# PEER gate-matrix construction for the second token half: bf16 one-hot operands, a three-part gate split and accumulating matmuls

A Trainium2 kernel in Tile, reviewed for correctness before it was run.

## The reference

~~~python
import math
import jax, jax.numpy as jnp
from jax import lax
import numpy as np
D_MODEL = 1024
BATCH = 1
SEQ = 256
DEPTH = 4
N_MIXERS = 3
N_HEADS = 16
HEAD_DIM = 64
BLOCK = 128
SWA_KV_HEADS = 2
SWA_WINDOW = 128
DIL_PATTERNS = ((128, 1), (512, 4), (2048, 16))
MLA_Q_RANK = 256
MLA_KV_RANK = 128
MLA_NOPE = 64
MLA_ROPE = 32
MLA_V = 64
ROPE_THETA = 10000.0
REL_BUCKETS = 32
REL_MAX_DIST = 2048
PEER_HEADS = 8
PEER_KEYS = 128
PEER_EXPERTS = PEER_KEYS * PEER_KEYS
PEER_DKEY = 256
PEER_TOPK = 16
PEER_CHUNK = 128
DN_ALPHA = (2 * DEPTH) ** 0.25
DN_BETA = (8 * DEPTH) ** -0.25
LN_EPS = 1e-5
RMS_EPS = 1e-6
NEG = -1e30
N_SWA = (DEPTH + 2) // 3
N_DIL = (DEPTH + 1) // 3
N_MLA = DEPTH // 3
kernel_name = "hybrid_swa_dilated_mla_peer_deepnorm"
f32 = jnp.float32
def layer_norm(x, g, b):
    xf = x.astype(f32)
    mu = xf.mean(-1, keepdims=True)
    var = jnp.square(xf - mu).mean(-1, keepdims=True)
    return ((xf - mu) * lax.rsqrt(var + LN_EPS) * g + b).astype(x.dtype)
def rms_norm(x, g):
    xf = x.astype(f32)
    return (xf * lax.rsqrt(jnp.square(xf).mean(-1, keepdims=True) + RMS_EPS) * g).astype(x.dtype)
def rel_bucket(dist):
    max_exact = REL_BUCKETS // 2
    n = jnp.maximum(dist, 0)
    nf = jnp.maximum(n, 1).astype(f32)
    large = max_exact + (jnp.log(nf / max_exact) / math.log(REL_MAX_DIST / max_exact)
                         * (REL_BUCKETS - max_exact)).astype(jnp.int32)
    large = jnp.minimum(large, REL_BUCKETS - 1)
    return jnp.where(n < max_exact, n, large)
def banded_attention(q, k, v, rel_bias, max_dist, dilation):
    b, hk, g, L, dh = q.shape
    nb = L // BLOCK
    qb = q.reshape(b, hk, g, nb, BLOCK, dh)
    def band(t):
        tb = t.reshape(b, hk, nb, BLOCK, t.shape[-1])
        prev = jnp.concatenate([jnp.zeros_like(tb[:, :, :1]), tb[:, :, :-1]], axis=2)
        return jnp.concatenate([prev, tb], axis=3)
    kb, vb = band(k), band(v)
    s = jnp.einsum('bhgnqd,bhnkd->bhgnqk', qb, kb).astype(f32) * (dh ** -0.5)
    qi = jnp.arange(BLOCK)[:, None]
    kj = jnp.arange(2 * BLOCK)[None, :]
    dist = BLOCK + qi - kj
    bias = rel_bias[rel_bucket(dist * dilation)].astype(f32)
    bias = jnp.moveaxis(bias, -1, 0).reshape(hk, g, BLOCK, 2 * BLOCK)
    valid = ((dist >= 0) & (dist <= max_dist))[None] & \
        ((jnp.arange(nb)[:, None, None] > 0) | (kj >= BLOCK)[None])
    s = jnp.where(valid, s + bias[:, :, None], NEG)
    m = s.max(-1, keepdims=True)
    p = jnp.exp(s - m)
    l = p.sum(-1, keepdims=True)
    o = jnp.einsum('bhgnqk,bhnkd->bhgnqd', p, vb) / l
    lse = (m + jnp.log(l))[..., 0]
    return o.reshape(b, hk, g, L, dh), lse.reshape(b, hk, g, L)
def swa_mixer(x, w_in, sinks, w_out, rel_bias):
    b, s, _ = x.shape
    grp = N_HEADS // SWA_KV_HEADS
    q, k, v = jnp.split(x @ w_in, [N_HEADS * HEAD_DIM, (N_HEADS + SWA_KV_HEADS) * HEAD_DIM], axis=-1)
    q = q.reshape(b, s, SWA_KV_HEADS, grp, HEAD_DIM).transpose(0, 2, 3, 1, 4)
    k = k.reshape(b, s, SWA_KV_HEADS, HEAD_DIM).transpose(0, 2, 1, 3)
    v = v.reshape(b, s, SWA_KV_HEADS, HEAD_DIM).transpose(0, 2, 1, 3)
    o, lse = banded_attention(q, k, v, rel_bias, SWA_WINDOW - 1, 1)
    sink = sinks.astype(f32).reshape(SWA_KV_HEADS, grp)[None, :, :, None]
    o = o * jax.nn.sigmoid(lse - sink)[..., None]
    o = o.transpose(0, 3, 1, 2, 4).reshape(b, s, N_HEADS * HEAD_DIM).astype(x.dtype)
    return o @ w_out
def dilated_mixer(x, w_in, w_out, rel_bias):
    b, s, _ = x.shape
    n_pat = len(DIL_PATTERNS)
    proj = (x @ w_in).reshape(b, s, n_pat, 3, N_HEADS, HEAD_DIM)
    outs, lses = [], []
    for gi, (window, dil) in enumerate(DIL_PATTERNS):
        seg = dil * BLOCK
        sp = -(-s // seg) * seg
        t = jnp.pad(proj[:, :, gi], ((0, 0), (0, sp - s), (0, 0), (0, 0), (0, 0)))
        m_len = sp // dil
        t = t.reshape(b, m_len, dil, 3, N_HEADS, HEAD_DIM).transpose(3, 0, 2, 4, 1, 5)
        t = t.reshape(3, b * dil, N_HEADS, m_len, HEAD_DIM)
        o, lse = banded_attention(t[0][:, :, None], t[1], t[2], rel_bias, window // dil, dil)
        o = o[:, :, 0].reshape(b, dil, N_HEADS, m_len, HEAD_DIM).transpose(0, 3, 1, 2, 4)
        o = o.reshape(b, sp, N_HEADS, HEAD_DIM)[:, :s]
        lse = lse[:, :, 0].reshape(b, dil, N_HEADS, m_len).transpose(0, 3, 1, 2).reshape(b, sp, N_HEADS)[:, :s]
        outs.append(o)
        lses.append(lse)
    o = jnp.stack(outs, 0)
    wts = jax.nn.softmax(jnp.stack(lses, 0), axis=0)
    o = (wts[..., None] * o).sum(0).reshape(b, s, N_HEADS * HEAD_DIM).astype(x.dtype)
    return o @ w_out
def rope(t, pos):
    half = t.shape[-1] // 2
    freq = ROPE_THETA ** (-jnp.arange(half, dtype=f32) / half)
    ang = pos[:, None].astype(f32) * freq[None, :]
    cos, sin = jnp.cos(ang), jnp.sin(ang)
    tf = t.astype(f32)
    t1, t2 = tf[..., :half], tf[..., half:]
    return jnp.concatenate([t1 * cos - t2 * sin, t1 * sin + t2 * cos], -1).astype(t.dtype)
def mla_mixer(x, w_in, q_norm, w_uq, kv_norm, w_ukv, w_out):
    b, s, _ = x.shape
    c_q, c_kv, k_r = jnp.split(x @ w_in, [MLA_Q_RANK, MLA_Q_RANK + MLA_KV_RANK], axis=-1)
    q = (rms_norm(c_q, q_norm) @ w_uq).reshape(b, s, N_HEADS, MLA_NOPE + MLA_ROPE).transpose(0, 2, 1, 3)
    kv = (rms_norm(c_kv, kv_norm) @ w_ukv).reshape(b, s, N_HEADS, MLA_NOPE + MLA_V).transpose(0, 2, 1, 3)
    pos = jnp.arange(s)
    q = jnp.concatenate([q[..., :MLA_NOPE], rope(q[..., MLA_NOPE:], pos)], -1)
    k_r = rope(k_r[:, None], pos)
    k = jnp.concatenate([kv[..., :MLA_NOPE], jnp.broadcast_to(k_r, (b, N_HEADS, s, MLA_ROPE))], -1)
    v = kv[..., MLA_NOPE:]
    scale = (MLA_NOPE + MLA_ROPE) ** -0.5
    nb = s // BLOCK
    qb = q.reshape(b, N_HEADS, nb, BLOCK, MLA_NOPE + MLA_ROPE).transpose(2, 0, 1, 3, 4)
    def query_block(args):
        qblk, n = args
        sc = jnp.einsum('bhqd,bhkd->bhqk', qblk, k).astype(f32) * scale
        qpos = n * BLOCK + jnp.arange(BLOCK)
        sc = jnp.where(pos[None, :] <= qpos[:, None], sc, NEG)
        return jnp.einsum('bhqk,bhkd->bhqd', jax.nn.softmax(sc, axis=-1), v)
    o = lax.map(query_block, (qb, jnp.arange(nb)))
    o = o.transpose(1, 0, 3, 2, 4).reshape(b, s, N_HEADS * MLA_V).astype(x.dtype)
    return o @ w_out
def peer(x, w_q, keys, u, v):
    b, s, d = x.shape
    t = x.reshape(b * s, d)
    n_tok = b * s
    q = (t @ w_q).reshape(n_tok, PEER_HEADS, 2, PEER_DKEY // 2)
    sc = jnp.einsum('thpd,hpkd->thpk', q, keys).astype(f32)
    s_top, i_top = lax.top_k(sc, PEER_TOPK)
    cand = s_top[:, :, 0, :, None] + s_top[:, :, 1, None, :]
    cand_idx = i_top[:, :, 0, :, None] * PEER_KEYS + i_top[:, :, 1, None, :]
    best, sel = lax.top_k(cand.reshape(n_tok, PEER_HEADS, PEER_TOPK * PEER_TOPK), PEER_TOPK)
    idx = jnp.take_along_axis(cand_idx.reshape(n_tok, PEER_HEADS, -1), sel, axis=-1)
    gate = jax.nn.softmax(best, axis=-1)
    nc = n_tok // PEER_CHUNK
    hk = PEER_HEADS * PEER_TOPK
    def token_chunk(args):
        tc, ic, gc = args
        ue = jnp.take(u, ic, axis=0)
        ve = jnp.take(v, ic, axis=0)
        h = jax.nn.gelu(jnp.einsum('cd,ced->ce', tc, ue).astype(f32), approximate=False)
        return jnp.einsum('ce,ced->cd', gc * h, ve)
    y = lax.map(token_chunk, (t.reshape(nc, PEER_CHUNK, d), idx.reshape(nc, PEER_CHUNK, hk),
                              gate.reshape(nc, PEER_CHUNK, hk)))
    return y.reshape(b, s, d).astype(x.dtype)
def setup_inputs(seed: int = 0) -> dict:
    key = jax.random.key(seed)
    ks = iter(jax.random.split(key, 32))
    D = D_MODEL
    def nrm(shape, scale):
        return jax.random.normal(next(ks), shape, f32) * scale
    x = nrm((BATCH, SEQ, D), 1.0)
    rel_bias = nrm((REL_BUCKETS, N_HEADS), 0.5)
    ln_g = 1.0 + nrm((DEPTH, 2, D), 0.02)
    ln_b = nrm((DEPTH, 2, D), 0.02)
    swa_w_in = nrm((N_SWA, D, (N_HEADS + 2 * SWA_KV_HEADS) * HEAD_DIM), D ** -0.5)
    swa_sinks = nrm((N_SWA, N_HEADS), 1.0)
    swa_w_out = nrm((N_SWA, N_HEADS * HEAD_DIM, D), DN_BETA * (N_HEADS * HEAD_DIM) ** -0.5)
    dil_w_in = nrm((N_DIL, D, len(DIL_PATTERNS) * 3 * N_HEADS * HEAD_DIM), D ** -0.5)
    dil_w_out = nrm((N_DIL, N_HEADS * HEAD_DIM, D), DN_BETA * (N_HEADS * HEAD_DIM) ** -0.5)
    mla_w_in = nrm((N_MLA, D, MLA_Q_RANK + MLA_KV_RANK + MLA_ROPE), D ** -0.5)
    mla_q_norm = 1.0 + nrm((N_MLA, MLA_Q_RANK), 0.02)
    mla_w_uq = nrm((N_MLA, MLA_Q_RANK, N_HEADS * (MLA_NOPE + MLA_ROPE)), MLA_Q_RANK ** -0.5)
    mla_kv_norm = 1.0 + nrm((N_MLA, MLA_KV_RANK), 0.02)
    mla_w_ukv = nrm((N_MLA, MLA_KV_RANK, N_HEADS * (MLA_NOPE + MLA_V)), MLA_KV_RANK ** -0.5)
    mla_w_out = nrm((N_MLA, N_HEADS * MLA_V, D), DN_BETA * (N_HEADS * MLA_V) ** -0.5)
    peer_w_q = nrm((DEPTH, D, PEER_HEADS * PEER_DKEY), D ** -0.5)
    peer_keys = nrm((DEPTH, PEER_HEADS, 2, PEER_KEYS, PEER_DKEY // 2), (PEER_DKEY // 2) ** -0.5)
    peer_u = nrm((DEPTH, PEER_EXPERTS, D), D ** -0.5)
    peer_v = nrm((DEPTH, PEER_EXPERTS, D), DN_BETA * PEER_HEADS ** -0.5)
    return {"x": x, "rel_bias": rel_bias, "ln_g": ln_g, "ln_b": ln_b,
            "swa_w_in": swa_w_in, "swa_sinks": swa_sinks, "swa_w_out": swa_w_out,
            "dil_w_in": dil_w_in, "dil_w_out": dil_w_out,
            "mla_w_in": mla_w_in, "mla_q_norm": mla_q_norm, "mla_w_uq": mla_w_uq,
            "mla_kv_norm": mla_kv_norm, "mla_w_ukv": mla_w_ukv, "mla_w_out": mla_w_out,
            "peer_w_q": peer_w_q, "peer_keys": peer_keys, "peer_u": peer_u, "peer_v": peer_v}
def reference(x, rel_bias, ln_g, ln_b, swa_w_in, swa_sinks, swa_w_out, dil_w_in, dil_w_out,
              mla_w_in, mla_q_norm, mla_w_uq, mla_kv_norm, mla_w_ukv, mla_w_out,
              peer_w_q, peer_keys, peer_u, peer_v):
    for i in range(DEPTH):
        kind, j = i % N_MIXERS, i // N_MIXERS
        if kind == 0:
            y = swa_mixer(x, swa_w_in[j], swa_sinks[j], swa_w_out[j], rel_bias)
        elif kind == 1:
            y = dilated_mixer(x, dil_w_in[j], dil_w_out[j], rel_bias)
        else:
            y = mla_mixer(x, mla_w_in[j], mla_q_norm[j], mla_w_uq[j], mla_kv_norm[j],
                          mla_w_ukv[j], mla_w_out[j])
        x = layer_norm(DN_ALPHA * x + y, ln_g[i, 0], ln_b[i, 0])
        y = peer(x, peer_w_q[i], peer_keys[i], peer_u[i], peer_v[i])
        x = layer_norm(DN_ALPHA * x + y, ln_g[i, 1], ln_b[i, 1])
    return x
_drawn_inputs = setup_inputs
def setup_inputs(seed=0):
    import zlib
    import numpy as np
    out = dict(_drawn_inputs(seed))
    spreads = {}
    factors = {'swa_sinks': 6.069, 'mla_q_norm': 8.0, 'mla_kv_norm': 8.0}
    for name, (base, spread) in spreads.items():
        noise = np.random.default_rng([zlib.crc32(name.encode()), seed]).standard_normal(out[name].shape)
        drawn = base * np.exp(spread * noise) if base else spread * noise
        out[name] = __import__('jax').numpy.asarray(drawn.astype(out[name].dtype))
    for name, factor in factors.items():
        out[name] = (out[name] * factor).astype(out[name].dtype)
    return out
~~~

## The kernel before

This version passed the check below.

Parts that the change does not touch are left out, as marked.

~~~python
import math
import numpy as np
import concourse.bacc as bacc
import concourse.bass as bass
import concourse.tile as tile
from concourse import mybir
from concourse.bass import IndirectOffsetOnAxis
from concourse.bass_utils import run_bass_kernel_spmd
F32 = mybir.dt.float32
F32R = mybir.dt.float32r
BF = mybir.dt.bfloat16
I32 = mybir.dt.int32
U32 = mybir.dt.uint32
AF = mybir.ActivationFunctionType
OP = mybir.AluOpType
AX = mybir.AxisListType
PSUM = bass.MemoryType.PSUM
DRAM = bass.MemoryType.DRAM
T = 256
D = 1024
DEPTH = 4
NH = 16
HD = 64
ALPHA = (2 * DEPTH) ** 0.25
LN_EPS = 1e-5
RMS_EPS = 1e-6
NEG = -1e30
LOW = -3.3e38
RW = 383
OFFS = [sum(16 // (c + 1) for c in range(a)) for a in range(16)]
NCAND = 50
RAWBUFS = 3
SPLITAHEAD = 2
TAIL = 4
YTAIL = 5
ET = mybir.EngineType
ORDERED = {ET.PE, ET.DVE, ET.Activation, ET.SP}
class Kernel:
# ... lines 39 to 63 left out
    def _load(self):
# ... lines 65 to 67 left out
        r = self.stream.tile([128, 1024], F32, name="raw", bufs=RAWBUFS)
# ... lines 69 to 71 left out
    def _split(self, dst=None):
        nc, i = self.nc, self.n_split
        r, w = self.raw.pop(i)
        if dst is None:
            dst = [self.stream.tile([128, 1024], F32R, name=nm, bufs=4) for nm in ("hi", "lo")]
# ... lines 77 to 90 left out
    def next_gates(self, i):
        self.clear(999)
        self.gates.append(self.dram.tile([128 * 128 * 128, 1], F32, name=f"gates{i}"))
# ... lines 94 to 129 left out
    def small(self, shape=(128, 512), dt=F32):
        return self.ps.tile(list(shape), dt, name="sm", bufs=2)
    def hps(self):
        t = self.ps.tile([128, 512], F32, name="hp", bufs=2)
        return t[:, :T]
    def psy(self):
        return [[self.ps.tile([128, 512], F32, name=f"y{2 * t + b}", bufs=1) for b in range(2)] for t in range(2)]
    def asmall(self):
# ... lines 138 to 141 left out
        if self.y_free:
            return self.ps.tile([128, 512], F32, name=f"y{k}", bufs=1)
        return self.ps.tile([128, 512], F32, name="hp", bufs=2)
    def norm_stats(self, t, y):
        nc = self.nc
        xt = self.x[:, t, :]
        st = self.misc.tile([128, 16], F32, name="lnst", bufs=2)
# ... lines 149 to 175 left out
    def new_z(self):
        self.zh = self.stream.tile([128, 8, T], F32R, name="zh", bufs=1)
        self.zl = self.stream.tile([128, 8, T], F32R, name="zl", bufs=1)
# ... lines 179 to 186 left out
    def turn_hi(self, t, ps, diag=None):
        nc = self.nc
        todo = []
        for q, p in enumerate(ps):
            for k in range(4):
                o, i = p[:, k * 128:k * 128 + 128], self.x[:, t, (4 * q + k) * 128:(4 * q + k + 1) * 128]
                if diag is not None:
                    nc.tensor.matmul(o, i, diag, start=False, stop=True, skip_group_check=True)
                else:
                    nc.tensor.transpose(o, i, self.ident)
            o = (slice(None), slice(4 * q, 4 * q + 4), slice(t * 128, t * 128 + 128))
            p = p.rearrange("p (k c) -> p k c", k=4)
# ... lines 199 to 204 left out
    def sum_norm(self, w, first, last, ln, turn=True, begin=True):
# ... lines 206 to 224 left out
        if turn:
            self.new_z()
            todo = self.turn_hi(0, [self.ps.tile([128, 512], F32, name=f"y{q}", bufs=1) for q in range(2)])
# ... lines 228 to 235 left out
        diag = self.misc.tile([128, T], F32, name="gtmp", bufs=2)[:, 0:128]
# ... lines 237 to 240 left out
        self.norm_end(1, st[1], b)
    def carve(self, *shape, dt=F32):
        n = 1
        for s in shape:
            n *= s
        if dt == BF:
            n //= 2
        o = self.w_off
# ... lines 249 to 251 left out
        if dt != F32:
            v = v.bitcast(dt)
        if len(shape) > 1:
            names = "abcd"[:len(shape)]
            v = v.rearrange("p (" + " ".join(names) + ") -> p " + " ".join(names),
                            **{c: s for c, s in zip(names[1:], shape[1:])})
        return v
    def ring(self, n, *shape, dt=F32):
        return [self.carve(*shape, dt=dt) for _ in range(n)]
    def attn_scores(self, terms):
        ps = [self.asmall() for _ in range(2)]
        n = len(terms[0])
        k0 = 128 * self.turned
        for o, q0, ks in ((0, 128, slice(0, 256)), (256, 0, slice(k0, k0 + 128))):
            for i in range(n):
                for e in range(2):
                    qT, kT, r = terms[e][i]
                    self.nc.tensor.matmul(ps[e][:, o:o + ks.stop - ks.start], qT[r, q0:q0 + 128], kT[r, ks],
                                          start=(i == 0), stop=(i == n - 1), skip_group_check=True)
        return ps
    def attn_bias(self, p, bias, scale, pt, nm):
        nc = self.nc
        nc.vector.tensor_tensor_reduce(pt[:, 0:256], p[:, 0:256], bias[:, 0:256], -scale, 3e38,
                                       OP.add, OP.min, nm[1])
        b = 128 * (1 - self.turned)
        nc.vector.tensor_tensor_reduce(pt[:, 256:384], p[:, 256:384], bias[:, b:b + 128], -scale, 3e38,
                                       OP.add, OP.min, nm[0])
    def attn_exp(self, pt, nm, l):
        nc = self.nc
        nc.scalar.activation(pt[:, 0:256], pt[:, 0:256], AF.Exp, bias=nm[1], scale=-1.0, accum_out=l[1])
        nc.scalar.activation(pt[:, 256:384], pt[:, 256:384], AF.Exp, bias=nm[0], scale=-1.0, accum_out=l[0])
    def attn_norm(self, pt, r):
        nc = self.nc
        nc.vector.tensor_scalar(pt[:, 0:256], pt[:, 0:256], r[1], None, op0=OP.mult)
        nc.vector.tensor_scalar(pt[:, 256:384], pt[:, 256:384], r[0], None, op0=OP.mult)
    def attn_trans(self, pt, ptT):
        nc = self.nc
        p = self.asmall()
        for k, c in enumerate((2, 1, 0) if self.turned else (2, 0, 1)):
            nc.tensor.transpose(p[:, 128 * k:128 * k + 128], pt[:, 128 * c:128 * c + 128], self.ident)
        nc.vector.tensor_copy(ptT, p[:, 0:384])
    def attn_pv(self, o, v, ptT, first, last):
        for e, t in ((0, 0), (1, 0), (1, 1), (0, 1)):
            r, a = slice(64 * e, 64 * e + 64), 128 * t
            self.nc.tensor.matmul(o[r, a:256], v[:, t ^ self.turned, r], ptT[e][:, 2 * a:256 + a], start=first and t == 0,
                                  stop=last and t == 1, skip_group_check=True)
    def out_begin(self, ost):
        self.new_z()
# ... lines 300 to 320 left out
    def out_end(self):
        self.out_splits(8)
        while self.n_out < 8 - TAIL:
            self.out_chunk()
        self.y_free = True
        w = []
        for c in range(8 - TAIL, 8):
            if c == 7:
                self.split_to(self.n_use, [self.misc.tile([128, 1024], F32R, name="wk", bufs=2) for _ in range(2)])
            w.append(self.nxt(max(min(SPLITAHEAD, 6 - c), 0)) + (self.zh[:, c, :], self.zl[:, c, :]))
        self.sum_norm(w, False, True, self.ln_slice(1), turn="mix" not in self.dbg)
    def vtrans(self, vT, v):
        p = self.small()
        for s in range(2):
            self.nc.tensor.transpose(p[:, s * 128:s * 128 + 128], vT[:, s * 128:s * 128 + 128], self.ident)
        self.nc.vector.tensor_copy(v, p[:, 0:256].rearrange("p (s c) -> p s c", s=2))
    @staticmethod
    def r8(hl):
        return [z.rearrange("p (k c) -> p k c", c=128) for z in hl]
    def xproj(self, dst, turned=False):
        if self.begun is not None:
# ... lines 342 to 345 left out
            for k in range(8):
                self.nc.tensor.matmul(ps, hi[:, k, :], self.zl[:, k, :], start=False, stop=k == 7,
                                      skip_group_check=True)
        else:
            ps = self.hps()
# ... lines 351 to 353 left out
    def xpart(self, ps, hi, lo, t):
        ts = slice(128 * t, 128 * t + 128)
        for p, w in enumerate((hi, lo)):
            for k in range(8):
                self.nc.tensor.matmul(ps[:, ts], w[:, k, :], self.zh[:, k, ts], start=t + p + k == 0, stop=False,
                                      skip_group_check=True)
    def xbegin(self):
        hi, lo = self.r8(self.nxt(0))
# ... lines 362 to 364 left out
    def otile(self, c):
        return self.ps.tile([128, 512], F32, name=f"y{2 + c % 2}", bufs=1) if self.y_free else self.hps()
# ... lines 367 to 376 left out
    def a_trans(self, it):
        for e in range(2):
            self.attn_trans(it["pt"][e], it["ptT"][e])
    def a_pv(self, it, o, first=True, last=True):
        self.attn_pv(o, it["v"], it["ptT"], first, last)
    def pipeline(self, items, gains, ost, before, first=lambda c: None, after=lambda c: None):
# ... lines 383 to 410 left out
    def swa(self, j):
# ... lines 412 to 421 left out
        sinks = self.a["sinks"]
        nc.sync.dma_start(sk, bass.AP(tensor=sinks.tensor, offset=sinks.offset + 16 * j, ap=[[0, 128], [1, 16]]))
        self.xproj(kT, True)
        self.xproj(vT, True)
        self.vtrans(vT, v)
        bias = self.aux[:, 0:4096].rearrange("p (h s) -> p h s", h=16)
        def sink(c, s):
            sv = s.rearrange("p a (e t) -> p a e t", e=2)
            skc = sk[:, 2 * c:2 * c + 2][:, :, None].to_broadcast([128, 2, 2])
            nc.vector.tensor_add(sv[:, 2], sv[:, 0], skc)
            nc.vector.tensor_scalar(s[:, 2], s[:, 2], 88.0, None, op0=OP.min)
            nc.scalar.activation(s[:, 3], s[:, 2], AF.Exp)
        def gains(it):
            s = it["s"]
            nc.vector.tensor_add(s[:, 4], s[:, 3], s[:, 1])
            nc.vector.reciprocal(s[:, 5], s[:, 4])
        items = [dict(c=c, heads=(c, c + 8), s=st[c % 2], ix=[(0, 1), (2, 3)], pt=pts[2 * (c % 2):][:2],
                      ptT=ptTs[2 * (c % 2):][:2], v=v, scale=HD ** -0.5, bias=lambda h: bias[:, h, :],
                      terms=lambda e, c=c: [(qTs[c], kT, slice(64 * e, 64 * e + 64))]) for c in range(8)]
        ahead = 1 if self.started else 2
        for c in range(ahead):
            self.xproj(qTs[c])
        if not self.started:
            first = self.layers[0]
            todo = self.to_mask
            self.load_biases(first, nc.sync, slice(2, 4))
            self.to_mask = todo
            self.load_norms(first - 1, nc.sync)
        def after(c):
            sink(c, st[c % 2])
        def before(c):
            if ahead <= c + 1 < 8:
                self.xproj(qTs[c + 1])
            if c == 5 and not self.started:
                self.started = True
        if not self.started:
            self.mask_biases(2)
        self.pipeline(items, gains, ost, before, lambda c: self.mask_biases(2) if c else None, after)
    def dilated(self, j):
        nc = self.nc
        self.turned = 1
        qkv = self.ring(2, 3, 3, T)
        vs = self.ring(2, 3, 2, 128)
        pts = self.ring(8, 384)
        ptTs = self.ring(4, 384)
        st = self.ring(2, 6, 12)
        red = self.ring(2, 3, 4)
        ost = self.carve(8, T)
        bias = [self.aux[:, 4096 * g:4096 * g + 4096].rearrange("p (h s) -> p h s", h=16) for g in range(3)]
        def gains(s, rd):
            sv = s.rearrange("p a (x g) -> p a x g", g=3)
            nc.vector.tensor_reduce(rd[:, 0], sv[:, 0], axis=AX.X, op=OP.min)
            nc.vector.tensor_sub(sv[:, 2], rd[:, 0][:, :, None].to_broadcast([128, 4, 3]), sv[:, 0])
            nc.scalar.activation(s[:, 3], s[:, 2], AF.Exp)
            nc.vector.tensor_mul(s[:, 4], s[:, 3], s[:, 1])
            nc.vector.tensor_reduce(rd[:, 1], sv[:, 4], axis=AX.X, op=OP.add)
            nc.vector.reciprocal(rd[:, 2], rd[:, 1])
            nc.vector.tensor_mul(sv[:, 5], sv[:, 3], rd[:, 2][:, :, None].to_broadcast([128, 4, 3]))
        def item(c, g):
            q, k = qkv[c % 2], 6 * c + 2 * g
            return dict(c=c, heads=(2 * c, 2 * c + 1), s=st[c % 2], ix=[(g, 3 + g), (6 + g, 9 + g)],
                        pt=[pts[(k + e) % 8] for e in range(2)], ptT=[ptTs[(k + e) % 4] for e in range(2)],
                        v=vs[c % 2][:, g], scale=HD ** -0.5, bias=lambda h: bias[g][:, h, :],
                        terms=lambda e: [(q[:, g, 0, :], q[:, g, 1, :], slice(64 * e, 64 * e + 64))])
        def proj(n, w):
# ... lines 487 to 538 left out
    def mla(self, j):
# ... lines 540 to 553 left out
        cos, sin = self.aux[:, 640:896], self.aux[:, 896:1152]
        mm = nc.tensor.matmul
        y = self.psy()
        for k2 in range(4):
# ... lines 558 to 565 left out
        for t in range(2):
            for a, b, q in parts:
                nc.vector.tensor_tensor_reduce(tmp[:, 0:b - a], cs[:, t, a:b], cs[:, t, a:b], 1.0, 0.0,
                                               OP.mult, OP.add, rs[:, t, q:q + 1])
                nc.scalar.activation(rs[:, t, 2 + q:3 + q], rs[:, t, q:q + 1], AF.Sqrt,
                                     scale=1.0 / (b - a), bias=self.eps[:, 1:2])
        for t in range(2):
            nc.vector.reciprocal(rs[:, t, 4:6], rs[:, t, 2:4])
            for a, b, q in parts:
                nc.vector.scalar_tensor_tensor(cs[:, t, a:b], cs[:, t, a:b], rs[:, t, 4 + q:5 + q],
                                               gain[:, a:b], op0=OP.mult, op1=OP.mult)
        def rope(dst):
            for w, tab in ((0, cos), (1, sin)):
                pw = yield
                if w == 0:
                    nc.vector.tensor_mul(dst, pw, tab)
                else:
                    nc.vector.tensor_mul(tmp, pw, tab)
                    nc.vector.tensor_add(dst, dst, tmp)
            yield
        r = rope(krT)
        next(r)
        ch, cl = [self.misc.tile([128, 3, T], F32R, name="wk", bufs=2) for _ in range(2)]
        for w in range(2):
# ... lines 590 to 593 left out
            if w == 0:
                for t in range(2):
                    p = self.small((128, 4, 128))
                    for k in range(3):
                        nc.tensor.transpose(p[:, k, :], cs[:, t, 128 * k:128 * k + 128], self.ident)
                    o = (slice(None), slice(0, 3), slice(t * 128, t * 128 + 128))
                    nc.scalar.activation(ch[o], p[:, 0:3, :], AF.Copy)
# ... lines 601 to 603 left out
        for c in range(0, 8, 2):
            ps = self.ps.tile([128, 2, T], F32, name="hp", bufs=2)
# ... lines 606 to 609 left out
        y = self.psy()
        self.proj_n(y, hi, lo, ch[:, 2, :], cl[:, 2, :], True, True)
        for t in range(2):
            for b in range(2):
# ... lines 614 to 639 left out
    def pace(self, budget):
        self.paced += budget
        while self.paced > 0:
            c = next(self.side, None)
            if c is None:
                return True
            if c == 0:
                self.paced = 0.0
            self.paced -= c
        return False
    def peer_scores(self, i):
# ... lines 651 to 654 left out
        def scores(hp2):
            p = self.small((128, 2, 2, 128))
            for q in range(2):
                hp = 2 * hp2 + q
                for t in range(2):
                    nc.tensor.matmul(p[:, t, q, :], qT[hp % 4][:, t * 128:t * 128 + 128], keys[:, hp, :],
                                     start=True, stop=True)
            nc.scalar.activation(self.sc[:, :, 2 * hp2:2 * hp2 + 2, :], p, AF.Copy)
        for hp in range(16):
# ... lines 664 to 670 left out
    def topk_gen(self, ids, val, tab, ready):
        nc = self.nc
        V = nc.vector
# ... lines 674 to 676 left out
        pos, posf = self.carve(8, 16, dt=U32), self.carve(128)
        wa, sj = self.carve(8, 16), self.carve(8, 16, dt=BF)
        ge, ohb = self.carve(4, 16, 16), self.carve(4, 16, 16, dt=BF)
        best, code = self.carve(8, 16), self.carve(128)
        idi, idj = self.carve(2, 128, dt=I32), self.carve(128, dt=I32)
        stk = self.carve(3, 128)
        row, col = stk[:, 0, :], stk[:, 1, :]
        den = self.carve(3, 8)
        def top16(vals, idx, src, c):
# ... lines 686 to 695 left out
        for t in range(2):
# ... lines 697 to 710 left out
            yield 0.2
            V.scalar_tensor_tensor(wa, wa, 64.0, self.steps[:, 16:32][:, None, :].to_broadcast([128, 8, 16]),
                                   op0=OP.mult, op1=OP.add)
            yield 0.28
            V.tensor_copy(sj, f[:, :, 1, :])
            yield 0.28
            for a, off in enumerate(OFFS):
                if a in (0, 1, 2, 3, 4, 5, 8):
                    nb = 16 // (a + 1)
                    na = len([1 for c in range(a, 16) if 16 // (c + 1) == nb])
                    o = cand[:, :, off:off + na * nb].rearrange("p h (a b) -> p h a b", b=nb)
                    V.tensor_add(o, s4[:, :, 0, a:a + na][:, :, :, None].to_broadcast([128, 8, na, nb]),
                                 s4[:, :, 1, 0:nb][:, :, None, :].to_broadcast([128, 8, na, nb]))
                    yield 0.25
            for h in range(8):
                yield from top16(best[:, h, :], pos[:, h, :], cand[:, h, :], 0.22)
            V.tensor_copy(posf, pos.rearrange("p a b -> p (a b)"))
            yield 0.28
            shape = [128, 4, 16, 16]
            halves = [(slice(h, h + 4), slice(16 * h, 16 * h + 64)) for h in (0, 4)]
            for hs, ks in halves:
                pv = posf[:, ks].rearrange("p (h k) -> p h k", h=4)
                V.tensor_tensor(ge, pv[:, :, :, None].to_broadcast(shape),
                                self.steps[:, 0:16][:, None, None, :].to_broadcast(shape), op=OP.is_ge)
                yield 1.23
                V.tensor_mul(ge, ge, wa[:, hs][:, :, None, :].to_broadcast(shape))
                yield 1.3
                V.tensor_reduce(code[:, ks].rearrange("p (h k) -> p h k", h=4), ge, axis=AX.X, op=OP.add)
                yield 1.23
            V.tensor_copy(idi[:, 0, :], code)
            yield 0.28
            V.tensor_scalar(idi[:, 1, :], idi[:, 0, :], 6, None, op0=OP.logical_shift_right)
            yield 0.28
            V.tensor_scalar(idj, idi[:, 0, :], 63, None, op0=OP.bitwise_and)
            yield 0.28
            V.tensor_copy(code, idj)
# ... lines 747 to 749 left out
            for hs, ks in halves:
                pv = posf[:, ks].rearrange("p (h k) -> p h k", h=4)
                V.tensor_tensor(ohb, pv[:, :, :, None].to_broadcast(shape),
                                self.iota[:, 0:16][:, None, None, :].to_broadcast(shape), op=OP.is_equal)
                yield 1.23
                V.tensor_mul(ohb, ohb, sj[:, hs][:, :, None, :].to_broadcast(shape))
                yield 0.7
                V.tensor_reduce(col[:, ks].rearrange("p (h k) -> p h k", h=4), ohb, axis=AX.X, op=OP.add)
                yield 1.23
            V.tensor_copy(row, idi[:, 1, :])
            yield 0.28
            if t == 0:
                V.tensor_scalar(row, row, 128.0, self.steps[:, 32:33], op0=OP.mult, op1=OP.add)
                yield 0.28
                V.scalar_tensor_tensor(col, col, 16384.0, row, op0=OP.mult, op1=OP.add)
                yield 0.28
                V.tensor_copy(ids, col)
                yield 0.28
            V.tensor_copy(den[:, 0, :][:, :, None], best[:, :, 0:1])
            V.tensor_sub(best, best, den[:, 0, :][:, :, None].to_broadcast([128, 8, 16]))
            yield 0.5
            nc.scalar.activation(best, best, AF.Exp)
            yield 0.2
            V.tensor_reduce(den[:, 1, :], best, axis=AX.X, op=OP.add)
            yield 0.28
            V.reciprocal(den[:, 2, :], den[:, 1, :])
            yield 0.2
            V.tensor_mul((stk[:, 2, :] if t else val).rearrange("p (h k) -> p h k", h=8), best,
                         den[:, 2, :][:, :, None].to_broadcast([128, 8, 16]))
            yield 0.28
            if t == 0:
                ready()
        yield 0
        yield 0
        p = self.small((128, 4, 128))
        for q in range(3):
            nc.tensor.transpose(p[:, q, :], stk[:, q, :], self.ident)
        V.tensor_copy(tab, p[:, 0:3, :])
        yield 0.55
    def weights_gen(self, tab, keep):
        nc = self.nc
        V = nc.vector
        shape = [128, 2, 4, 128]
        units = {}
        def build(u):
            ts = slice(124 - 4 * u, 128 - 4 * u)
            ab = self.misc.tile(shape, F32, name="wk", bufs=2)
            V.tensor_tensor(ab, self.iota[:, None, None, :].to_broadcast(shape),
                            tab[:, 0:2, ts][:, :, :, None].to_broadcast(shape), op=OP.is_equal)
            V.tensor_mul(ab[:, 1], ab[:, 1], tab[:, 2, ts][:, :, None].to_broadcast([128, 4, 128]))
            units[u] = ab
        build(0)
        yield 1
        kept, due = None, None
        for u in range(34):
            if u + 1 < 32:
                build(u + 1)
            p = None
            if u < 32:
                p = self.ps.tile([128, 4, 128], F32, name=f"y{u % 4}", bufs=1)
                ab = units.pop(u)
                for k in range(4):
                    nc.tensor.matmul(p[:, k, :], ab[:, 0, k, :], ab[:, 1, k, :], start=True, stop=True)
            if due is not None:
                due()
            due = keep(256 - 4 * u, kept.rearrange("p t j -> p j t")) if kept is not None else None
            kept = p
            yield 1
    def scatter(self, i, ids, val):
        tc = self.tc
        sent = []
        for h in range(8):
            head = f"gates {i} {h}"
            new = []
            for k in range(16 * h, 16 * h + 16):
                ins = self.nc.gpsimd.indirect_dma_start(
                    self.gates[i], IndirectOffsetOnAxis(ap=ids[:, k:k + 1], axis=0), val[:, k:k + 1], None,
                    compute_op=OP.add).ins
                if new:
                    tc.declare_no_dep(ins, group=head, reason="experts of one head differ")
                self.all_done(ins, sent, "the same token's gates of another head")
                tc.add_to_no_dep_group(head, ins)
                new.append(ins)
            sent = new
        return sent
    def all_done(self, ins, sent, reason):
        for old in sent:
            self.tc.add_manual_dep(ins, old.name, mybir.DependencyInfo(
                mybir.DependencyClass.Sync, mybir.DependencyReason.DATA), reason=reason)
    def peer(self, i, turn):
        nc = self.nc
        self.new_work()
        iv = self.misc.tile([128, 2, 128], F32, name="gt", bufs=2)
        ids, val = iv[:, 0, :].bitcast(I32), iv[:, 1, :]
        tab = self.misc.tile([128, 3, 128], F32, name="tab", bufs=1)
        self.sc = self.carve(2, 16, 128)
        self.sc_ready, self.paced = 0, 0.0
        sent = []
        rate = 2.0
        def ready():
            self.clear(999)
            sent.extend(self.scatter(i, ids, val))
        self.side = self.topk_gen(ids, val, tab, ready)
        self.peer_scores(i)
        G = [self.big.tile([128, 64, T], F32, name="G0", bufs=1), None]
        done = [0, T]
        def keep(t0, p):
            ts = slice(t0, t0 + 4)
            n = [min(max(done[0] - 64 * f, 0), 64) for f in range(2)]
            for f in range(2):
                if n[f] < 64:
                    nc.scalar.activation(G[f][:, n[f]:64, ts], p[:, 64 * f + n[f]:64 * f + 64, :], AF.Copy)
            done[1] = t0
            def due():
                for f in range(2):
                    if n[f]:
                        g = G[f][:, 0:n[f], ts]
                        nc.vector.tensor_mul(g, g, p[:, 64 * f:64 * f + n[f], :])
            return due
        started = False
        late = iter(())
        def times(g, tmp, td):
            nc.vector.tensor_mul(g[:, td:T], g[:, td:T], tmp[:, td:T])
            yield 1
        rows = self.gates[i].rearrange("(n b p c) o -> n p b (c o)", b=2, p=128, c=128)
        gts = []
        def fetch(n):
            while len(gts) < min(n, 64):
                gt = self.misc.tile([128, 2, 128], F32, name="gt", bufs=2)
                ins = nc.sync.dma_start(gt, rows[len(gts)]).ins
                if not gts:
                    self.all_done(ins, sent, "the gates are read")
# ... lines 882 to 887 left out
        def split_g(j):
            gz = self.misc.tile([128, 4, T], F32R, name="wk", bufs=2)
# ... lines 890 to 893 left out
        for j in range(128):
# ... lines 895 to 897 left out
            if j == 64 and not started:
                self.pace(9999)
                G[1] = self.big.tile([128, 64, T], F32, name="G1", bufs=1)
# ... lines 901 to 905 left out
            if td < T:
                tmp = self.misc.tile([128, T], F32, name="gtmp", bufs=2)
# ... lines 908 to 912 left out
            if self.pace(rate) and not started:
                started = True
                if G[1] is None:
                    G[1] = self.big.tile([128, 64, T], F32, name="G1", bufs=1)
                self.side, self.paced = self.weights_gen(tab, keep), 0.0
                rate = 35.0 / (125 - j)
            if j == 64 and i + 1 in self.layers:
# ... lines 920 to 957 left out
        for k in range(0, YTAIL, 2):
            m = min(2, YTAIL - k)
            if m == 2:
                gz = self.misc.tile([128, 2, 2, T], F32R, name="wk", bufs=2)
                gh, gl = gz[:, 0], gz[:, 1]
            else:
                gh, gl = [self.misc.tile([128, 1, T], F32R, name="gtmp", bufs=2) for _ in range(2)]
# ... lines 965 to 967 left out
            for q in range(m):
                w.append(self.nxt(min(SPLITAHEAD, YTAIL - 1 - k - q)) + (gh[:, q], gl[:, q]))
        self.sum_norm(w, False, True, self.ln_slice(0), turn, (i + 1) % 3 != 2)
    def new_work(self):
        self.work = self.big.tile([128, 16384], F32, name="G1", bufs=1)
        self.w_off = 0
    def new_aux(self):
        self.aux = self.big.tile([128, 16384], F32, name="G0", bufs=1)
        self.to_mask = []
    def load_norms(self, i, q, part=slice(0, 4)):
        lnp = self.a["lnp"]
        for w in range(4)[part]:
            k = 2 * i + 1 + w // 2
            if 0 <= k < 2 * DEPTH:
                o = 12288 + 1024 * w
                q.dma_start(self.aux[:, o:o + 1024],
                            bass.AP(tensor=lnp.tensor, offset=lnp.offset + 2048 * k + 1024 * (w % 2),
                                    ap=[[0, 128], [1, 1024]]))
    def load_biases(self, k, q, part=slice(0, 4)):
# ... lines 987 to 989 left out
        if k % 3 == 2 and part.start == 0:
            q.dma_start(aux[:, 0:256], a["mla_mask"])
            for nm, off, w in (("mla_gq", 256, 256), ("mla_gkv", 512, 128)):
                src = a[nm]
                q.dma_start(aux[:, off:off + w], bass.AP(tensor=src.tensor, offset=src.offset + (k // 3) * w,
                                                         ap=[[0, 128], [1, w]]))
            q.dma_start(aux[:, 640:1152], a["rope"])
# ... lines 997 to 1002 left out
        for h in hs[part]:
            q.dma_start(slot[-1][:, h:h + 4], bass.AP(tensor=src.tensor, offset=src.offset + RW * h,
                                                      ap=[[1, 128], [RW, 4], [1, 256]]))
        if self.started:
# ... lines 1007 to 1010 left out
    def mask_biases(self, n=99):
        while self.to_mask and n:
            n -= 1
            slot, hs, w, g = self.to_mask.pop(0)
            m = self.masks[:, 256 * g:256 * g + 256][:, None, :].to_broadcast([128, hs.stop - hs.start, 256])
            self.nc.vector.tensor_add(slot[w][:, hs], slot[-1][:, hs], m)
    def ln_slice(self, k):
        o = 12288 + 2048 * k
        return self.aux[:, o:o + 1024], self.aux[:, o + 1024:o + 2048]
    def setup(self):
        nc, a = self.nc, self.a
        self.ident = self.misc.tile([128, 128], F32, name="ident", bufs=1)
        nc.scalar.dma_start(self.ident, a["ident"])
        self.x = self.misc.tile([128, 2, 1024], F32, name="x", bufs=1)
# ... lines 1025 to 1027 left out
            nc.sync.dma_start(self.x[:, t, :], a["x"][t * 128:t * 128 + 128, :])
            if t == 0:
                nc.sync.dma_start(oh[0:32], a["bucket"])
        nc.scalar.dma_start(rb[0:32], a["rel_bias"])
        for _ in range(2):
            self._load()
        self.eps = self.misc.tile([128, 4], F32, name="eps", bufs=1)
        nc.vector.memset(self.eps[:, 0:1], LN_EPS)
        nc.vector.memset(self.eps[:, 1:2], RMS_EPS)
        p = self.small()
        nc.tensor.matmul(p[0:16, 0:RW], rb[0:32], oh[0:32], start=True, stop=True)
        nc.scalar.activation(rr[0:16], p[0:16, 0:RW], AF.Copy, scale=HD ** 0.5)
        self.relb = self.dram.tile([16, RW], F32, name="relb")
        nc.sync.dma_start(self.relb, rr[0:16])
        self.prefetch()
        self.new_z()
        for t in range(2):
            self.turn_lo(self.turn_hi(t, [self.asmall() for _ in range(2)]))
            self.split_to(0)
        self.prefetch()
        self.masks = self.misc.tile([128, 1024], F32, name="masks", bufs=1)
        nc.sync.dma_start(self.masks, a["masks"])
        self.new_aux()
        self.load_biases(self.layers[0], nc.sync, slice(0, 2))
        self.zero = self.misc.tile([128, 128], F32, name="zero", bufs=1)
        nc.vector.memset(self.zero, 0.0)
        self.steps = self.misc.tile([128, 33], F32, name="steps", bufs=1)
        nc.gpsimd.dma_start(self.steps, a["steps"])
        self.iota = self.misc.tile([128, 128], F32, name="iota", bufs=1)
        nc.gpsimd.dma_start(self.iota, a["iota"])
    def build(self):
        tc = self.tc
        with tc.tile_pool(name="big", bufs=1) as self.big, tc.tile_pool(name="stream", bufs=1) as self.stream, \
                tc.tile_pool(name="misc", bufs=1) as self.misc, \
                tc.tile_pool(name="dram", bufs=1, space=DRAM) as self.dram, \
                tc.tile_pool(name="ps", bufs=1, space=PSUM) as self.ps, tc.manual_schedule(engines=ORDERED):
            self.plan()
            self.pool_share, self.pool_acc = 0.0, 0.0
            self.n_as = 0
            self.y_free = True
            self.started, self.begun = False, None
            self.gates, self.to_clear, self.clear_rate, self.clear_acc = [], [], 0.0, 0.0
            self.setup()
            self.next_gates(self.layers[0])
            self.clear_rate = 2.0
            for i in self.layers:
                self.new_work()
                self.pool_share = 0.0
                (self.swa, self.dilated, self.mla)[i % 3](i // 3)
                if "mix" in self.dbg and i == self.layers[-1]:
                    break
                self.peer(i, i != self.layers[-1])
def rel_bucket(d):
    n = np.maximum(d, 0)
    nf = np.maximum(n, 1).astype(np.float32)
    large = 16 + (np.log(nf / np.float32(16)) / np.float32(math.log(2048 / 16)) * np.float32(16)).astype(np.int32)
    return np.where(n < 16, n, np.minimum(large, 31))
def constants():
    d = np.arange(RW) - 127
    bucket = (np.arange(32)[:, None] == rel_bucket(d)[None, :]).astype(np.float32)
    t = np.arange(128)[:, None] + 128
# ... lines 1089 to 1097 left out
    rope = np.concatenate([np.tile(np.concatenate([cos, cos]), (4, 1)),
                           np.tile(np.concatenate([-sin, sin]), (4, 1))], 1).astype(np.float32)
    return {"bucket": bucket, "masks": masks, "mla_mask": mla_mask, "rope": rope,
            "ident": np.eye(128, dtype=np.float32),
            "steps": np.concatenate([np.tile(np.concatenate([OFFS, np.diff(OFFS, prepend=0)]), (128, 1)),
                                     np.arange(128)[:, None]], 1).astype(np.float32),
            "iota": np.tile(np.arange(128, dtype=np.float32), (128, 1))}
def cols(w):
    n, k, c = w.shape
    return np.ascontiguousarray(w.reshape(n, k // 128, 128, c // 128, 128).transpose(0, 3, 2, 1, 4)).reshape(
        n, c // 128, 128, k)
def layout(x, rel_bias, ln_g, ln_b, swa_w_in, swa_sinks, swa_w_out, dil_w_in, dil_w_out,
# ... lines 1110 to 1117 left out
    w = f(swa_w_in)
    n = w.shape[0]
    q = w[:, :, :1024].reshape(n, D, NH, HD)[:, :, perm].reshape(n, D, 1024)
    a["swa_w"] = cols(np.concatenate([w[:, :, 1024:], q], 2))
    a["swa_wo"] = np.ascontiguousarray(f(swa_w_out).reshape(n, NH, HD, D)[:, perm]).reshape(n, 8, 128, D)
    a["sinks"] = np.ascontiguousarray(f(swa_sinks)[:, perm])
    w = f(dil_w_in)
    n = w.shape[0]
    a["dil_w"] = cols(np.ascontiguousarray(
        w.reshape(n, D, 3, 3, 8, 128).transpose(0, 1, 4, 2, 3, 5)).reshape(n, D, 9216))
    a["dil_wo"] = f(dil_w_out).reshape(n, 8, 128, D)
    w = f(mla_w_in)
    n = w.shape[0]
    a["mla_wc"] = np.ascontiguousarray(w[:, :, :384].reshape(n, 4, 2, 128, 384).transpose(0, 1, 3, 2, 4)).reshape(
        n, 4, 128, 768)
    kr = w[:, :, 384:]
    swap = np.concatenate([kr[:, :, 16:], kr[:, :, :16]], 2)
    a["mla_wr"] = cols(np.concatenate([kr] * 4 + [swap] * 4, 2))
    w = f(mla_w_uq).reshape(n, 256, NH, 96)
    nope = w[..., :64].reshape(n, 256, 4, 256)
# ... lines 1138 to 1144 left out
    a["mla_gq"], a["mla_gkv"] = f(mla_q_norm), f(mla_kv_norm)
    a["peer_wq"] = cols(f(peer_w_q))
    a["peer_keys"] = np.ascontiguousarray(f(peer_keys).reshape(DEPTH, 16, 128, 128).transpose(0, 3, 1, 2))
    u = f(peer_u).reshape(DEPTH, 128, 128, 8, 128)
# ... lines 1149 to 1152 left out
def kernel(**inputs):
    a = layout(**inputs)
    nc = bacc.Bacc("TRN2", target_bir_lowering=False, num_devices=1, dynamic_dma_scratch_size=4096)
    aps = {k: nc.dram_tensor("in_" + k, v.shape, F32, kind="ExternalInput").ap() for k, v in a.items()}
    out = nc.dram_tensor("y", (T, D), F32, kind="ExternalOutput").ap()
# ... lines 1158 to 1162 left out
~~~

## The change

The per-token gate matrices for tokens 128 to 255 are built from one-hot rows and gate-weighted one-hot columns, then multiplied on the tensor engine. This version builds those operands in bf16, so that the vector work can use its packed 16-bit mode and the matmuls are no longer fp32. Full gate precision is kept by splitting each gate into three bf16 parts and accumulating three matmuls per token in PSUM. A paired bf16 iota table, filled once during the first attention layer, keeps the innermost step at one in the column comparison and the products.

~~~diff
--- before.py
+++ after.py
@@ -452,8 +452,9 @@
         def before(c):
             if ahead <= c + 1 < 8:
                 self.xproj(qTs[c + 1])
             if c == 5 and not self.started:
+                nc.vector.tensor_copy(self.iota2, self.iota[:, :, None].to_broadcast([128, 128, 2]))
                 self.started = True
         if not self.started:
             self.mask_biases(2)
         self.pipeline(items, gains, ost, before, lambda c: self.mask_biases(2) if c else None, after)
@@ -783,22 +784,37 @@
         yield 0
         p = self.small((128, 4, 128))
         for q in range(3):
             nc.tensor.transpose(p[:, q, :], stk[:, q, :], self.ident)
-        V.tensor_copy(tab, p[:, 0:3, :])
+        V.tensor_copy(tab[:, 0:3], p[:, 0:3, :])
         yield 0.55
+        left = stk[:, 0, :]
+        V.tensor_sub(left, p[:, 2, :], tab[:, 2])
+        yield 0.28
+        V.tensor_copy(tab[:, 3], left)
+        yield 0.28
+        V.tensor_sub(left, left, tab[:, 3])
+        yield 0.28
+        V.tensor_copy(tab[:, 4], left)
+        yield 0.28
     def weights_gen(self, tab, keep):
         nc = self.nc
         V = nc.vector
-        shape = [128, 2, 4, 128]
         units = {}
         def build(u):
             ts = slice(124 - 4 * u, 128 - 4 * u)
-            ab = self.misc.tile(shape, F32, name="wk", bufs=2)
-            V.tensor_tensor(ab, self.iota[:, None, None, :].to_broadcast(shape),
-                            tab[:, 0:2, ts][:, :, :, None].to_broadcast(shape), op=OP.is_equal)
-            V.tensor_mul(ab[:, 1], ab[:, 1], tab[:, 2, ts][:, :, None].to_broadcast([128, 4, 128]))
-            units[u] = ab
+            ab = self.misc.tile([128, 2048], BF, name="wk", bufs=2)
+            rows = ab[:, 0:512].rearrange("p (k i) -> p k i", k=4)
+            cols = ab[:, 512:2048].rearrange("p (q m j k) -> p q m j k", q=3, m=2, k=2)
+            pairs = tab[:, :, ts].rearrange("p q (m k) -> p q m k", k=2)
+            V.tensor_tensor(cols[:, 2], self.iota2[:, None].to_broadcast([128, 2, 128, 2]),
+                            pairs[:, 1][:, :, None, :].to_broadcast([128, 2, 128, 2]), op=OP.is_equal)
+            for m in range(2):
+                V.tensor_mul(cols[:, :, m], cols[:, 2, m][:, None].to_broadcast([128, 3, 128, 2]),
+                             pairs[:, 2:5, m][:, :, None, :].to_broadcast([128, 3, 128, 2]))
+            V.tensor_tensor(rows, self.iota2[:, :, 0][:, None, :].to_broadcast([128, 4, 128]),
+                            tab[:, 0, ts][:, :, None].to_broadcast([128, 4, 128]), op=OP.is_equal)
+            units[u] = rows, cols
         build(0)
         yield 1
         kept, due = None, None
         for u in range(34):
@@ -806,11 +822,12 @@
                 build(u + 1)
             p = None
             if u < 32:
                 p = self.ps.tile([128, 4, 128], F32, name=f"y{u % 4}", bufs=1)
-                ab = units.pop(u)
+                rows, cols = units.pop(u)
                 for k in range(4):
-                    nc.tensor.matmul(p[:, k, :], ab[:, 0, k, :], ab[:, 1, k, :], start=True, stop=True)
+                    for q in range(3):
+                        nc.tensor.matmul(p[:, k, :], rows[:, k, :], cols[:, q, k // 2, :, k % 2], start=q == 0, stop=q == 2)
             if due is not None:
                 due()
             due = keep(256 - 4 * u, kept.rearrange("p t j -> p j t")) if kept is not None else None
             kept = p
@@ -840,9 +857,9 @@
         nc = self.nc
         self.new_work()
         iv = self.misc.tile([128, 2, 128], F32, name="gt", bufs=2)
         ids, val = iv[:, 0, :].bitcast(I32), iv[:, 1, :]
-        tab = self.misc.tile([128, 3, 128], F32, name="tab", bufs=1)
+        tab = self.misc.tile([128, 5, 128], BF, name="tab", bufs=1)
         self.sc = self.carve(2, 16, 128)
         self.sc_ready, self.paced = 0, 0.0
         sent = []
         rate = 2.0
@@ -1054,8 +1071,9 @@
         self.steps = self.misc.tile([128, 33], F32, name="steps", bufs=1)
         nc.gpsimd.dma_start(self.steps, a["steps"])
         self.iota = self.misc.tile([128, 128], F32, name="iota", bufs=1)
         nc.gpsimd.dma_start(self.iota, a["iota"])
+        self.iota2 = self.misc.tile([128, 128, 2], BF, name="iota2", bufs=1)
     def build(self):
         tc = self.tc
         with tc.tile_pool(name="big", bufs=1) as self.big, tc.tile_pool(name="stream", bufs=1) as self.stream, \
                 tc.tile_pool(name="misc", bufs=1) as self.misc, \
~~~

## The check

The check is the build for the chip, then a run in the instruction-level simulator with its race detector on. The run must end, and the outputs must be finite and agree with the reference within bounds. The ways it can end:

A. it passes
B. a data race: two accesses to the same memory (SBUF, PSUM or DRAM) that nothing orders, a PSUM bank conflict among them
C. a semaphore race: a wait that different increments can meet, or an increment or clear that is not ordered with a wait and can change what the wait sees
D. deadlock or hang: instructions wait on each other for ever, whether the build finds the cycle, the simulator stops, or the run times out
E. NaN or inf turns up in an output or on the way
F. wrong values: finite, but they differ from the reference by more than the check allows
G. a read of memory that was never written or still holds another tile's data, or an access out of bounds
H. the build refuses the kernel: no space, an operand or instruction that the hardware rules do not allow, or a check of the builder such as low-precision accumulation
I. the chip stops the program with an error

## The review, before the run

**In-place product (least trusted).** `V.tensor_mul(cols[:, :, m], cols[:, 2, m][:, None].to_broadcast(...), ...)` writes q = 0, 1, 2 while reading the one-hot stored at q = 2.
- In ascending order, q = 0 and q = 1 are written from an untouched one-hot. At q = 2 each element is read before its own slot is overwritten.
- A split of the pattern across two ports would break this. The Trainium skill's VectorE page says `tensor_tensor` has only the 1× and packed one-port modes, so it cannot happen here.
- A simulator that evaluates the whole operand first gives the same result.
- The m = 0 and m = 1 products touch disjoint columns.

**PSUM accumulation.** `p` is [128, 4, 128] fp32, exactly one bank, and each k now issues three matmuls with `start=q == 0, stop=q == 2`.
- The Trainium skill's PSUM page says a starting matmul clears written-bits over the whole bank for the quadrants it writes.
- Group k finishes (q = 2) before group k+1 starts, and PE is in `ORDERED`. A later clear therefore hits only finished columns, whose data stays.
- No groups interleave, so the missing `skip_group_check` is fine.
- `keep` and `due` still read the same tile, with unchanged dependencies and the same `y{u % 4}` rotation.

**Indices.**
- `cols` is 3·2·128·2 = 1536 elements, which fits `ab[:, 512:2048]`; `rows` is 512.
- Token 2m+k of a unit sits at `cols[:, q, m, :, k]`. The matmul reads `cols[:, q, k // 2, :, k % 2]`, which matches.
- `pairs[:, 1]` is the column index, `pairs[:, 2:5]` the gate parts and `tab[:, 0, ts]` the row index.
- Every vector operand has at most three free dimensions, as the old `[128, 2, 4, 128]` shape did.
- bf16 reads at odd offsets are element-aligned.

**Numerics.** Indices 0..127 are exact in bf16. The split takes `tab[:, 2]`, then the residue in `tab[:, 3]`, then in `tab[:, 4]`. That covers 24 significand bits, so the sum rebuilds the fp32 gate to rounding. Multiplying by 0 or 1 is exact and PSUM adds in fp32. Expert selection is not touched.

**Lifetime of the transpose tile `p` and of `stk`.** `p` is now read by the copy and again by `V.tensor_sub(left, p[:, 2, :], tab[:, 2])`, with a yield between.
- The preceding `yield 0` zeroes `paced`, so the tail resumes with a fresh 1.6 in the main loop.
- It spends 0.55 + 4·0.28 = 1.67 and issues its last operation in that same `pace` call. No foreign `sm` allocation falls between the two reads.
- `left` overwrites `stk[:, 0, :]` after the PE transpose read it. That is a tracked write-after-read, and `tensor_sub` needs the transposes of `p` anyway.
- Only one operand of that op is in PSUM.
- All uses of the work area precede generator exhaustion, hence precede the `G1` tile that reuses its slot.

**`iota2`.** It is written whole at `c == 5` of the first `swa`, under the same condition that sets `self.started`. Its first reader is `build` in `peer(0)`, later on the same ordered engine with a tracked dependency. `iota` arrives by a DMA that is also tracked.

**Slots.** `wk` is still 4096 bytes (2048 bf16) with two buffers, and it is allocated at the same program points. The slot ordering that built before is unchanged.

**Space.** `tab` shrinks from 1536 to 1280 bytes and `iota2` adds 512, a net +256 per partition. The visible tiles come to about 215 KiB. The Trainium skill gives 224 KiB of active SBUF, and the kernel asks for 4 KiB of DMA scratch, leaving 220. Some lines are not shown, so this cannot be closed completely, but 256 bytes is likely to fit.

**Dtype mix.** `tensor_sub` takes an fp32 and a bf16 input. VectorE converts integer and narrow inputs to fp32 internally, so this should be legal.

Chances: A 84%, B 2%, C 1%, D 2%, E 1%, F 3%, G 1%, H 5%, I 1%.

Forecast: A

## The result

The version passed the check. It also gave the right result on a Trainium2 chip.

## Why

The check passed and a Trainium2 run gave the right result. The code shows why the risky places below hold, apart from space, which the build settles. No run with a part removed is shown, so the slips described below were not run.

**In-place product.** `V.tensor_mul(cols[:, :, m], cols[:, 2, m][:, None].to_broadcast(...), ...)` reads the one-hot at q = 2 and writes q = 0, 1, 2.
- In ascending order, the first two passes write elsewhere. The third reads each element before replacing it.
- The Trainium skill's VectorE page gives `tensor_tensor` only the 1× mode and the packed one-port mode. No second port can start writing half-way through the pattern.
- The slip would be to keep the one-hot at q = 0. In ascending order the first pass would turn it into one-hot times part 0, and the later passes would multiply that by parts 1 and 2.

**Three matmuls into one bank.** `start=q == 0, stop=q == 2` sits inside `for k in range(4)`, so token k's group ends before token k+1's starting matmul.
- `p` is 4·128 fp32 values, one 2 KiB bank. By the Trainium skill's PSUM page, each starting matmul clears the written-bits of that bank in all the quadrants it writes, but not the data. No column whose group is still open loses its bits to another group.
- Swapping the loops, with q outside k, would break this. After q = 0, the bits would be set only for k = 3.
- At q = 1, tokens k = 0 to 2 would then overwrite part 0 instead of adding to it. Their gates would keep only the two small residues.

**Pairing of tokens.** Token 2m+k of a unit is `pairs[..., m, k]`, is stored at `cols[:, q, m, :, k]`, and is read as `cols[:, q, k // 2, :, k % 2]`. The row side reads `rows[:, k, :]` in the same token order. Exchanging `k // 2` and `k % 2` would pair the rows of tokens 1 and 2 of every unit with each other's columns, with finite wrong values.

**Precision.** Indices 0 to 127 fit bf16 exactly. The gate is rounded to bf16 in `tab[:, 2]`. `V.tensor_sub(left, p[:, 2, :], tab[:, 2])` takes the residue in fp32, and two more parts follow.
- Three 8-bit significands cover fp32's 24 bits.
- Each part is multiplied only by 0 or 1, and the sum is formed in fp32 PSUM.
- Making `left` bf16 would have lost the third part.

**The transposed tile `p` and `stk`.** `p` is read twice, with `yield 0.55` between.
- Two `yield 0` stand before the tail, and `pace` leaves `paced` at 0 after each. With the main loop's rate at 1.6 by then, the call after the second issues the whole tail: 1.6 − 0.55 − 3·0.28 = 0.21, still positive before the last step. The last yield leaves 1.6 − 1.67 = −0.07, so the generator ends in the next call, one trip later than before the change.
- `left` reuses `stk[:, 0, :]`. The subtraction needs the q = 2 transpose, which stands on PE after the q = 0 transpose that reads this slice.

**`iota2`.** The whole tile is written at `c == 5` of the first `swa`, before `peer(0)` reads it, both on the vector engine in its fixed order. The write exists only in `swa`. A build whose layers began with another mixer is not covered by the printed code (not run).

**Space and slots.** `wk` stays at 4096 bytes with two buffers. `tab` shrinks by 256 bytes and `iota2` adds 512. The build accepted the total.

**Not settled.** No error figures are shown, so the margin on the values is unknown. No timings are shown, so any gain in speed is unknown too.

## On a chip

A simulator pass would leave open the element order of the in-place `tensor_mul` inside the vector engine, since a model that reads the whole operand first would hide a wrong order; the simulator's method here is not shown. The Trainium skill's VectorE page supports the safe reading. The Trainium2 run that gave the right result agrees with that reading for this kernel.

## The review in hindsight

The forecast was right. Two steps decided it. The first was the in-place product, closed by the storage of the one-hot at the last q together with the modes open to `tensor_tensor`. The second was the bank count with the group order: "Group k finishes (q = 2) before group k+1 starts". The pacing sum 0.55 + 4·0.28 = 1.67 was also worked out rather than assumed.

One step was stated too broadly: "All uses of the work area precede generator exhaustion, hence precede the `G1` tile that reuses its slot." The branch `if j == 64 and not started:` calls `self.pace(9999)` and then makes the `G1` tile. `pace` stops at a `yield 0`, because `if c == 0: self.paced = 0.0`, so that call alone does not prove the generator has ended. The branch is the same before and after the change, and whether it was taken is not shown. It did not affect the forecast.

## What to carry to other kernels

When one fp32 matmul becomes several accumulating ones in a shared PSUM bank, check that no other group's starting matmul in that bank falls between one group's parts, because a starting matmul clears the written-bits of the whole bank in its quadrants. When a broadcast product overwrites its own source, check that the source is the last slice written and that the instruction has no mode that splits its pattern over two ports. When an fp32 factor is split into bf16 parts, count significand bits and keep the residues in fp32.
